# A change to a kernel

A Trainium2 kernel in raw Bass. Each change is traced through the code before it is run; then its result is given, and at the end why.

## The inputs

From the reference program:

~~~python
D_MODEL = 1024
BATCH = 1
SEQ = 128
DEPTH = 1
DEC_BATCH = 1
DEC_SEQ = 256
PAST_LEN = 128
GRID_W = 64
POOL_WIDTH = 512
POOL_GROUPS = 4
POOL_GROUP_DIM = POOL_WIDTH // POOL_GROUPS
POOL_WINDOWS = (2, 4, 8, 16)
MLSTM_HEADS = 4
MLSTM_HEAD_DIM = 128
MLSTM_WIDTH = MLSTM_HEADS * MLSTM_HEAD_DIM
MIX_WIDTH = POOL_WIDTH + MLSTM_WIDTH
N_DIR = 2
GATE_COLS = N_DIR * 2 * MLSTM_HEADS
IN_COLS = POOL_WIDTH + 4 * MLSTM_WIDTH + GATE_COLS
CHUNK = 64
N_EXPERTS = 64
TOP_K = 6
N_EXPERT_GROUPS = 8
TOPK_GROUPS = 4
EXPERT_DIM = 256
SHARED_DIM = 256
ROUTED_SCALE = 2.5
N_MOD = 6
EPS = 1e-6
kernel_name = "hybrid_pool_mlstm_moe_flow_step"
_drawn_inputs = setup_inputs
def setup_inputs(seed: int = 0) -> dict:
    key = jax.random.key(seed)
    ks = jax.random.split(key, 26)
    D = D_MODEL
    H, Dh = MLSTM_HEADS, MLSTM_HEAD_DIM
    def nrm(k, shape, s):
        return jax.random.normal(k, shape, jnp.float32) * s
    def gain(k):
        return 1.0 + nrm(k, (DEPTH, D), 0.05)
    b_i = nrm(ks[0], (DEPTH, N_DIR, 1, H), 0.1)
    b_f = 3.0 + 3.0 * jax.random.uniform(ks[1], (DEPTH, N_DIR, 1, H), jnp.float32)
    return {
        "x_prompt": nrm(ks[2], (BATCH, SEQ, D), 1.0),
        "x_sample": nrm(ks[3], (DEC_BATCH, DEC_SEQ, D), 1.0),
        "state_C": nrm(ks[4], (DEC_BATCH, DEPTH, N_DIR, H, Dh, Dh), 0.3),
        "state_n": nrm(ks[5], (DEC_BATCH, DEPTH, N_DIR, H, Dh), 0.3),
        "state_m": nrm(ks[6], (DEC_BATCH, DEPTH, N_DIR, H), 1.0),
        "c": nrm(ks[7], (DEC_BATCH, D), 1.0),
        "c_ctx": nrm(ks[8], (D,), 1.0),
        "w_ada": nrm(ks[9], (DEPTH, D, N_MOD * D), 0.5 * D ** -0.5),
        "b_ada": nrm(ks[10], (DEPTH, N_MOD * D), 0.1),
        "g_pre_mix": gain(ks[11]),
        "w_in": nrm(ks[12], (DEPTH, D, IN_COLS), D ** -0.5),
        "b_gate": jnp.concatenate([b_i, b_f], axis=2),
        "w_pool": nrm(ks[13], (DEPTH, POOL_GROUPS, POOL_GROUP_DIM, POOL_GROUP_DIM), POOL_GROUP_DIM ** -0.5),
        "pool_scale": 1.0 + nrm(ks[14], (DEPTH, POOL_WIDTH), 0.1),
        "w_out": nrm(ks[15], (DEPTH, MIX_WIDTH, D), MIX_WIDTH ** -0.5),
        "g_post_mix": gain(ks[16]),
        "g_pre_ffn": gain(ks[17]),
        "w_router": nrm(ks[18], (DEPTH, D, N_EXPERTS), D ** -0.5),
        "b_router": nrm(ks[19], (DEPTH, N_EXPERTS), 0.01),
        "w_expert_gu": nrm(ks[20], (DEPTH, N_EXPERTS, D, 2 * EXPERT_DIM), D ** -0.5),
        "w_expert_down": nrm(ks[21], (DEPTH, N_EXPERTS, EXPERT_DIM, D), EXPERT_DIM ** -0.5),
        "w_shared_gu": nrm(ks[22], (DEPTH, D, 2 * SHARED_DIM), D ** -0.5),
        "w_shared_down": nrm(ks[23], (DEPTH, SHARED_DIM, D), SHARED_DIM ** -0.5),
        "g_post_ffn": gain(ks[24]),
    }
def setup_inputs(seed=0):
    import zlib
    import numpy as np
    out = dict(_drawn_inputs(seed))
    spreads = {}
    factors = {'g_post_ffn': 4.048}
    for name, (base, spread) in spreads.items():
        noise = np.random.default_rng([zlib.crc32(name.encode()), seed]).standard_normal(out[name].shape)
        drawn = base * np.exp(spread * noise) if base else spread * noise
        out[name] = __import__('jax').numpy.asarray(drawn.astype(out[name].dtype))
    for name, factor in factors.items():
        out[name] = (out[name] * factor).astype(out[name].dtype)
    return out
~~~

## The kernel

This version passes the check below. Parts that the changes do not touch are left out, as marked.

~~~python
from contextlib import ExitStack
import numpy as np
import concourse.bass as bass
from concourse import mybir
P = 128
D = 1024
NC = D // P
T_CTX, T_LAT = 128, 256
T = T_CTX + T_LAT
NT = T // P
GRID_W = 64
WINDOWS = (2, 4, 8, 16)
# ... lines 13 to 17 left out
NE = 64
# ... lines 19 to 28 left out
ROUNDS = T // CAP - 1
N_OVER = (T * TOPK) // (CAP + 1) + 1
N_OVER += N_OVER % 2
N_TAB = NE + N_OVER + 2
MAIN_PAIRS = NE // 2
OVER_PAIRS = N_OVER // 2
# ... lines 35 to 40 left out
AX = mybir.AxisListType
C_IDENT = 0
# ... lines 43 to 75 left out
    def __init__(self, engine, semaphore, count=0):
        self.engine, self.semaphore, self.count = engine, semaphore, count
    def add(self, instruction):
        instruction.then_inc(self.semaphore, 1)
        self.count = self.count + 1
    def wait(self):
        self.engine.wait_ge(self.semaphore, self.count)
    def link(self, instruction):
        self.add(instruction)
        self.wait()
def build_layer(nc, t_in, t_out):
    with ExitStack() as ctx:
        cursor = [(nc.sbuf_base + 31) // 32 * 32]
        def at(name, shape, offset, dt=F32):
            return nc.alloc_sbuf_tensor_at(name, shape, dt, offset=offset)
        def place(name, shape, dt=F32):
            n = int(np.prod(shape[1:])) * 4
            n = (n + 31) // 32 * 32
            o = cursor[0]
            cursor[0] += n
            return nc.alloc_sbuf_tensor_at(name, shape, dt, offset=o)
        def region(nbytes):
            o = cursor[0]
            cursor[0] += nbytes
            return o
        def sem(name):
            return ctx.enter_context(nc.semaphore(name))
        w_gu, w_dn, w_lo, tail = [], [], [], []
        for s in range(SLOTS):
            w_lo.append(at(f"w_lo{s}", [P, NC, 2 * F], cursor[0], F32R))
            w_gu.append(place(f"w_gu{s}", [P, NC, 2 * F]))
            tail.append(cursor[0])
            w_dn.append(place(f"w_dn{s}", [P, 2, D]))
        x = place("x", [P, NT, D])
        tT_lo = at("tT_lo", [P, NC, T], cursor[0], F32R)
        hT = place("hT", [P, NC, T])
        w_hi = [at(f"w_hi{k}", [P, NC // 2, MW], tail[k], F32R) for k in range(2)]
# ... lines 113 to 118 stand in the diff
        small = place("small", [P, 48])
        scT = place("scT", [P, NC, 32])
        table_e = place("table_e", [1, N_TAB + 2], I32)
        BC = region(24576)
        Z = region(49152)
        assert cursor[0] <= nc.sbuf_usable_end, (cursor[0], nc.sbuf_usable_end)
        ident = const[:, C_IDENT:C_IDENT + P]
        tri = const[:, C_TRI:C_TRI + P]
        ones = const[:, C_ONES:C_ONES + P]
        iota = const[:, C_IOTA:C_IOTA + NE]
        def mask(d):
            return const[:, C_MASK + d * P:C_MASK + (d + 1) * P]
        xn = at("xn", [P, NT, D], BC)
        g_in = at("g_in", [36, T], BC)
        g_lf = at("g_lf", [36, T], BC + 1536)
        g_t = at("g_t", [36, T], BC + 3072)
        g_b = at("g_b", [36, T], BC + 4608)
        g_u = at("g_u", [36, T], BC + 6144)
        g_mx = at("g_mx", [36, T], BC + 7680)
        em = [at("em0", [P, NT, P], BC), at("em1", [P, NT, P], BC + 9280)]
        nd = [at("nd0", [P, NT, DV], BC + 6144), at("nd1", [P, NT, DV], BC + 7712)]
        kw = [at("kw0", [P, DH], BC + 10816), at("kw1", [P, DH], BC + 11328)]
        wgp = at("wgp", [P, NC, 100], BC + 12288)
        wgs = at("wgs", [P, NC, 16], BC + 15488)
        e_t = [at("e0", [P, 4, P], BC + 15104), at("e1", [P, 4, P], BC + 17152)]
        p_t = [at("p0", [P, 4, P], BC + 19200), at("p1", [P, 4, P], BC + 21248)]
        dT = [at("dT0", [P, T], BC + 15104), at("dT1", [P, T], BC + 17152)]
        w_pool = at("w_pool", [P, len(WINDOWS), P], BC + 21248)
        g_nat = at("g_nat", [36, 3, T], BC + 15104)
        bc = at("bc", [P, 6, D], BC)
        hgT = at("hgT", [P, NC, P], BC)
        y_hi = at("y_hi", [P, D], BC + 4096, F32R)
        y_lo = at("y_lo", [P, D], BC + 8192, F32R)
        sil = at("sil", [P, F], BC + 12288)
# ... lines 153 to 163 stand in the diff
        hsum = at("hsum", [P, NT, MW], Z)
        o_tok = at("o_tok", [P, NT, MW], Z + 6144)
        qT = at("qT", [P, H, T], Z + 12288)
        kT = at("kT", [P, H, T], Z + 18432)
        v1 = at("v1", [P, NT, H, DV], Z + 24576)
        k_tok = at("k_tok", [P, MW], Z + 30784)
        poolm = at("poolm", [P, len(WINDOWS), T_CTX + 2 * T_LAT], Z + 32832)
        c0n = at("c0n", [P, 2 * H, DV], Z + 43072)
        gT = at("gT", [P, 3, NT, 2 * H], Z + 47200)
        emT = at("emT", [P, NT, 2 * H], Z + 47488)
        modT = at("modT", [P, 2, NC, 2], Z + 47584)
        h_hi = at("h_hi", [P, NT, NC, P], Z, F32R)
        h_lo = at("h_lo", [P, NT, NC, P], Z + 12288, F32R)
        junk = at("junk", [P, D], Z + 36864)
        tn = at("tn", [P, D], Z + 24576)
        hp = at("hp", [P, NC, P], Z + 28672)
        hg = at("hg", [P, 2, 512], Z + 32768)
        f_acc = at("f_acc", [P, NT, D], Z + 36864)
        R = Z + 32768
# ... lines 183 to 187 left out
        top2 = at("top2", [P, NT * NG, 8], Z + 24576)
        gext = at("gext", [P, NT, NG + 4], Z + 25344)
        gout = at("gout", [P, NT, NG + 4], Z + 25536)
        best = at("best", [P, NT, 8], Z + 25728)
        flags = at("flags", [NE, ROUNDS, NE], Z + 26112)
        index = at("index", [NE, ROUNDS, NE], Z + 27392)
        match = at("match", [NE, ROUNDS, NE], Z + 28672)
        match2 = at("match2", [NE, ROUNDS, NE], Z + 29952)
        items = at("items", [NE, 8], Z + 31232)
        diag_e = at("diag_e", [NE, NE], Z + 31264)
        diag_r = at("diag_r", [NE, NE], Z + 31520)
        sum_sq = small[:, 0:3]
        rstd = small[:, 3:6]
# ... lines 201 to 210 left out
        psum = ctx.enter_context(nc.psum_tensor("psum", [P, 8 * 512], F32))
        def bank(b, a=0, z=512):
            return psum[:, 512 * b + a:512 * b + z]
        x_in, ct_in, const_in = sem("x_in"), sem("ct_in"), sem("const_in")
        rows_in, gate_in, pool_in = sem("rows_in"), sem("gate_in"), sem("pool_in")
        state_in, router_in, grow2_in = sem("state_in"), sem("router_in"), sem("grow2_in")
        gu_in = [sem(f"gu_in{s}") for s in range(SLOTS)]
        dn_in = [sem(f"dn_in{s}") for s in range(SLOTS)]
        gu_used = [sem(f"gu_used{s}") for s in range(SLOTS)]
        dn_used = [sem(f"dn_used{s}") for s in range(SLOTS)]
        out_sem, m_out = sem("out_sem"), sem("m_out")
        dve_own, act_own = sem("dve_own"), sem("act_own")
        zeroed, sc_ready, sq_ready, xn_ready = sem("zeroed"), sem("sc_ready"), sem("sq_ready"), sem("xn_ready")
        xT_done, mod_ready, modT_done, modT_ready = (
            sem("xT_done"), sem("mod_ready"), sem("modT_done"), sem("modT_ready"))
        mod_a_ready, h1_act, h1_dve = sem("mod_a_ready"), sem("h1_act"), sem("h1_dve")
        wgp_ready, gates_done, gates_read, z_done, z_act, z_dve = (
            sem("wgp_ready"), sem("gates_done"), sem("gates_read"), sem("z_done"), sem("z_act"), sem("z_dve"))
        abs_ready, soft_ready, scans_ready, w_ready, nat_ready = (
            sem("abs_ready"), sem("soft_ready"), sem("scans_ready"), sem("w_ready"), sem("nat_ready"))
        gT_done, gT_ready, em_ready, ktok_done, ktok_ready = (
            sem("gT_done"), sem("gT_ready"), sem("em_ready"), sem("ktok_done"), sem("ktok_ready"))
        w_hi_ready, w_lo_ready, half_used = sem("w_hi_ready"), sem("w_lo_ready"), sem("half_used")
        th_ready, tl_ready, mhi_ready = sem("th_ready"), sem("tl_ready"), sem("mhi_ready")
        dT_done, dT_ready, yp_done, yp_ready = sem("dT_done"), sem("dT_ready"), sem("yp_done"), sem("yp_ready")
        st_done, nm_done, masked, e_ready, p_ready = (
            sem("st_done"), sem("nm_done"), sem("masked"), sem("e_ready"), sem("p_ready"))
        pv_read = sem("pv_read")
        pv_done, nd_ready, unit_ready, kw_ready, c_ready = (
            sem("pv_done"), sem("nd_ready"), sem("unit_ready"), sem("kw_ready"), sem("c_ready"))
        yml_ready, mT_done, mT_ready, bc_done, bc_ready, mods_final = (
            sem("yml_ready"), sem("mT_done"), sem("mT_ready"), sem("bc_done"), sem("bc_ready"), sem("mods_final"))
        wo_done, msq, tn_ready, x1_ready, xsq, hp_ready, hi_ready, lo_ready = (
            sem("wo_done"), sem("msq"), sem("tn_ready"), sem("x1_ready"), sem("xsq"), sem("hp_ready"),
            sem("hi_ready"), sem("lo_ready"))
        h2T_done, h2T_ready = sem("h2T_done"), sem("h2T_ready")
        logit_done, prob_ready, emask_ready, pos_done, item_ready, tab_done, tab_ready = (
            sem("logit_done"), sem("prob_ready"), sem("emask_ready"), sem("pos_done"), sem("item_ready"),
            sem("tab_done"), sem("tab_ready"))
        sh_gu_done = sem("sh_gu_done")
        silu_ready, a_ready, aT_done, actT_ready = (
# ... lines 252 to 258 stand in the diff
        w_in = t_in["w_in"][0].rearrange("(c p) n -> p c n", p=P)
        w_out = t_in["w_out"][0].rearrange("(c p) n -> p c n", p=P)
        w_sgu = t_in["w_shared_gu"][0].rearrange("(p c) n -> p c n", c=NC)
        w_sdn = t_in["w_shared_down"][0].rearrange("(p j) n -> p j n", j=2)
        w_egu = t_in["w_expert_gu"][0].rearrange("e (p c) n -> e p c n", c=NC)
        w_edn = t_in["w_expert_down"][0].rearrange("e (p j) n -> e p j n", j=2)
        COL = {"u": 0, "q": MW, "k": 2 * MW, "v": 3 * MW, "o": 4 * MW}
        order = ["a0", "a1", "a2", "a3", "q", "a4", "a5", "k", "a6", "a7", "v", "a8", "a9", "o", "u",
                 "w0", "w1", "a10", "a11", "s"]
        chunk = {name: i for i, name in enumerate(order)}
        PRE = len(order) // SLOTS
# ... lines 270 to 307 left out
        def low(engine, k):
# ... lines 309 to 312 left out
            engine.tensor_tensor(w_lo[s][:, cs, :], w_gu[s][:, cs, :], w_hi[half][:, :, :].bitcast(F32), ALU.subtract)\
# ... lines 314 to 350 left out
        def _(sp):
# ... lines 352 to 377 left out
            n_pairs = sp.value_load(table_e[0:1, N_TAB:N_TAB + 1], min_val=0, max_val=OVER_PAIRS)
            def over_pair(jj, q):
                for half in range(2):
                    s = 2 * q + half
                    e = sp.value_load(table_e[0:1, bass.ds(jj * 4 + (NE + s), 1)], min_val=0, max_val=NE - 1)
# ... lines 383 to 388 left out
            with sp.If(n_pairs > 0):
                over_pair(0, 0)
            with sp.Else():
                sp.nop()
            with sp.If(n_pairs > 1):
                over_pair(0, 1)
                with sp.Fori(1, OVER_PAIRS // 2) as jj:
                    for q in range(2):
                        with sp.If(jj * 2 + q < n_pairs):
                            over_pair(jj, q)
                        with sp.Else():
                            sp.nop()
            with sp.Else():
                sp.nop()
# ... lines 403 to 409 left out
        def _(a):
            own = Chain(a, act_own)
            a.wait_ge(zeroed, 1)
# ... lines 413 to 572 left out
            def sh_silu(i):
# ... lines 574 to 577 left out
                if i:
                    a.wait_ge(a_ready, i)
# ... lines 580 to 611 left out
            def hg_evac(p):
                for n in range(2):
                    a.wait_ge(gathered, p * 2 + (n + 1))
                    a.activation(hg[:, n, :], bank(n), ACT.Copy).then_inc(hg_ready, 1)
            def hgT_evac(p):
                for n in range(2):
                    a.wait_ge(hgT_done, p * 2 + (n + 1))
                    a.activation(hgT[:, 4 * n:4 * n + 4, :].rearrange("p c s -> p (c s)"), bank(n), ACT.Copy)\
                        .then_inc(hgT_ready, 1)
            def pair(it, q):
# ... lines 622 to 624 left out
                a.wait_ge(a_ready, p + NT)
# ... lines 626 to 633 left out
            with a.Fori(0, MAIN_PAIRS // 2) as it:
# ... lines 635 to 637 left out
            n_pairs = a.value_load(table_e[0:1, N_TAB:N_TAB + 1], min_val=0, max_val=OVER_PAIRS)
            with a.If(n_pairs > 0):
                pair(MAIN_PAIRS // 2, 0)
            with a.Else():
                a.nop()
            with a.If(n_pairs > 1):
                pair(MAIN_PAIRS // 2, 1)
                with a.Fori(1, OVER_PAIRS // 2) as jj:
                    for q in range(2):
                        with a.If(jj * 2 + q < n_pairs):
                            pair(jj + MAIN_PAIRS // 2, q)
                        with a.Else():
                            a.nop()
            with a.Else():
                a.nop()
            last = n_pairs * 6 + (6 * MAIN_PAIRS + 6)
            own.link(a.activation(sum_sq2[:, 0:1], eps, ACT.Sqrt))
            for i in range(NT):
                a.wait_ge(f_added, last + (2 * i + 2))
                own.link(a.activation(hp[:, :, :].rearrange("p c q -> p (c q)"), f_acc[:, i, :], ACT.Square, accum_out=sum_sq[:, i:i + 1]))
# ... lines 658 to 660 left out
        def _(v):
# ... lines 662 to 665 left out
            v.memset(eps, EPS).then_inc(zeroed, 1)
            own.add(v.memset(modrow[:, :, :], 0.0))
            v.memset(grow[:, :, :, :], 0.0).then_inc(zeroed, 1)
# ... lines 669 to 672 left out
            own.link(v.reciprocal(rstd, sum_sq))
            for i in range(NT):
                v.tensor_scalar(xn[:, i, :], x[:, i, :], rstd[:, i:i + 1], None, ALU.mult).then_inc(xn_ready, 1)
# ... lines 676 to 682 left out
            def one_plus(i, g):
                return v.scalar_tensor_tensor(modrow[:, i:i + 2, :], modrow[:, i:i + 2, :], 1.0, grow[:, g, :, :],
                                              ALU.add, ALU.mult)
# ... lines 686 to 697 left out
            for c in range(NC // 2):
                for m, (lo, hi) in enumerate(((0, T_CTX), (T_CTX, T))):
                    v.tensor_scalar(hT[:, c, lo:hi], psum[:, T * c + lo:T * c + hi], modT[:, 1, c, m:m + 1],
                                    modT[:, 0, c, m:m + 1], ALU.mult, ALU.add).then_inc(h1_dve, 1)
            low(v, 0)
            for half in range(2):
# ... lines 704 to 706 left out
                v.tensor_tensor(tT_lo[:, cs, :], hT[:, cs, :], tT_hi[half][:, :, :].bitcast(F32), ALU.subtract)\
# ... lines 708 to 717 left out
            v.scalar_tensor_tensor(g_t[:, :], g_lf[:, :], -1.0, g_lf[:, :], ALU.mult, ALU.max).then_inc(abs_ready, 1)
            own.link(v.tensor_scalar(g_lf[:, :], g_lf[:, :], 0.0, None, ALU.min))
            v.wait_ge(soft_ready, 1)
            own.link(v.tensor_tensor(g_lf[:, :], g_lf[:, :], g_t[:, :], ALU.subtract))
# ... lines 722 to 725 left out
            own.link(v.tensor_tensor(g_u[:, :], g_in[:, :], g_b[:, :], ALU.subtract))
# ... lines 727 to 729 left out
            own.add(v.tensor_scalar(g_lf[:, :], g_mx[:, :], -1.0, None, ALU.mult))
# ... lines 731 to 749 left out
            v.tensor_tensor(modrow[:, 4:6, :], modrow[:, 4:6, :], grow[:, 1, :, :], ALU.mult).then_inc(mods_final, 1)
            one_plus(8, 2).then_inc(mods_final, 1)
# ... lines 752 to 754 left out
            def outputs(n):
# ... lines 756 to 763 left out
                own.link(v.scalar_tensor_tensor(den, raw, -1.0, raw, ALU.mult, ALU.max))
                own.link(v.tensor_tensor(den, den, emT[:, :, row:row + 1].rearrange("p i o -> p (i o)"), ALU.max))
                own.link(v.reciprocal(rden, den))
                for i in range(NT):
                    dst = hsum[:, i, DH * h:DH * (h + 1)]
                    if d == 0:
                        ins = v.tensor_scalar(dst, t[:, i, 0:DH], rden[:, i:i + 1], None, ALU.mult)
                    else:
                        ins = v.scalar_tensor_tensor(dst, t[:, i, 0:DH], rden[:, i:i + 1], dst, ALU.mult, ALU.add)
# ... lines 773 to 785 left out
            def probabilities(n):
# ... lines 787 to 794 left out
                own.add(v.tensor_tensor(p_t[n % 2][:, 0:cut, :], e_t[n % 2][:, 0:cut, :],
                                        bank(sa, 0, P * cut).rearrange("p (b t) -> p b t", b=cut), ALU.mult))
                v.tensor_tensor(p_t[n % 2][:, cut:4, :], e_t[n % 2][:, cut:4, :],
                                rest.rearrange("p (b t) -> p b t", b=4 - cut), ALU.mult).then_inc(p_ready, 1)
# ... lines 799 to 808 left out
            for i in range(NT):
                v.tensor_tensor(hsum[:, i, :], hsum[:, i, :], o_tok[:, i, :], ALU.mult).then_inc(yml_ready, 1)
            for i in range(NT):
                v.wait_ge(mhi_ready, i + 1)
                v.tensor_tensor(tT_lo[:, 4:8, P * i:P * i + P], bank(6 + i % 2).rearrange("p (h t) -> p h t", h=H),
                                tT_hi[1][:, :, P * i:P * i + P].bitcast(F32), ALU.subtract).then_inc(mT_ready, 1)
            def bcast(k, i):
                return bc[:, k + 3 * (i > 0), :]
            def mix_normed(i):
                v.wait_ge(msq, i + 1)
                own.link(v.reciprocal(rstd[:, i:i + 1], sum_sq[:, i:i + 1]))
# ... lines 820 to 822 left out
                v.scalar_tensor_tensor(tn[:, :], bank(2 * i, 0, 1024), rstd[:, i:i + 1], bcast(0, i), ALU.mult, ALU.mult)\
                    .then_inc(tn_ready, 1)
            def modulated(i):
# ... lines 826 to 833 left out
                own.link(v.scalar_tensor_tensor(flat, x[:, i, :].rearrange("p (q c) -> p q c", c=NC), rstd2[:, i:i + 1],
                                                bcast(1, i).rearrange("p (q c) -> p q c", c=NC), ALU.mult, ALU.mult))
                v.tensor_tensor(flat, flat, bcast(2, i).rearrange("p (q c) -> p q c", c=NC), ALU.add).then_inc(hp_ready, 1)
            def residual(i):
                v.wait_ge(tn_ready, i + 1)
                v.tensor_tensor(x[:, i, :], x[:, i, :], tn[:, :], ALU.add).then_inc(x1_ready, 1)
            def low_part(i):
                v.wait_ge(hi_ready, i + 1)
                v.tensor_tensor(h_lo[:, i, :, :], hp[:, :, :], h_hi[:, i, :, :].bitcast(F32), ALU.subtract)\
# ... lines 843 to 858 left out
            def sh_a(i):
# ... lines 860 to 862 left out
                v.tensor_tensor(act[:, :, :].rearrange("s j q -> s q j"), sil[:, :].rearrange("s (q j) -> s q j", j=2),
                                bank(SH_BANK[i], F, 2 * F).rearrange("s (q j) -> s q j", j=2), ALU.mult)\
                    .then_inc(a_ready, 1)
# ... lines 866 to 887 left out
            own.link(v.tensor_scalar(gext[:, :, 0:NG], gsel, BIG, NEG, ALU.mult, ALU.add))
            for i in range(NT):
                own.add(v.tensor_tensor(ext[:, i, 0:NE].rearrange("p (g e) -> p g e", g=NG),
                                        biased[:, i, :].rearrange("p (g e) -> p g e", g=NG),
                                        gsel[:, i, :].unsqueeze(2).broadcast_to([P, NG, NE // NG]), ALU.mult))
# ... lines 893 to 905 left out
            v.tensor_scalar(emask[:, :, :], chosen[:, :, 0:NE], 3 * NEG, None, ALU.is_equal).then_inc(emask_ready, 1)
            v.wait_ge(emask_ready, 1)
            def f_first(i):
                if i == 0:
                    v.wait_ge(out_sem, 32)
                for n in range(2):
# ... lines 912 to 915 left out
                    v.tensor_copy(f_acc[:, i, 512 * n:512 * (n + 1)], bank(5 + n)).then_inc(f_added, 1)
            sh_a(1)
            v.wait_ge(grow2_in, 32)
            v.tensor_tensor(modrow[:, 10:12, :], modrow[:, 10:12, :], grow[:, 0, :, :], ALU.mult).then_inc(grow2_ready, 1)
            own.link(v.tensor_tensor(comb[:, :, :], s_prob[:, :, :], emask[:, :, :], ALU.mult))
            own.link(v.tensor_reduce(wsum, comb[:, :, :], AX.X, ALU.add))
            own.link(v.reciprocal(wsum, wsum))
            for i in range(NT):
                own.add(v.tensor_scalar(comb[:, i, :], comb[:, i, :], wsum[:, i:i + 1], ROUTED_SCALE, ALU.mult, ALU.mult))
            own.wait()
            own.link(v.tensor_copy(comb2[:, :, :, 0], comb[:, :, :]))
            own.link(v.tensor_tensor(comb2[:, :, :, 1], comb[:, :, :], comb2[:, :, :, 0].bitcast(F32), ALU.subtract))
            v.wait_ge(pos_done, 1)
            ranks = bank(3, 0, NT * NE).rearrange("p (i e) -> p i e", i=NT)
            own.link(v.scalar_tensor_tensor(posm[:, :, :], ranks, 1.0, emask[:, :, :], ALU.add, ALU.mult))
            own.link(v.tensor_scalar(posm[:, :, :], posm[:, :, :], -1.0, None, ALU.add))
            own.add(v.tensor_copy(table_e[0:1, 0:NE], const[0:1, C_IOTA:C_IOTA + NE]))
            own.add(v.memset(rank0[:, 0:NE], 0.0))
            own.wait()
            def make_onehot(p, par):
# ... lines 936 to 942 stand in the diff
                                              rank0[:, bass.ds(item, 1)], posm[:, i, bass.ds(e, 1)], ALU.add, ALU.is_equal)
# ... lines 944 to 960 stand in the diff
            own.wait()
            fl = flags[:, :, :].rearrange("p r e -> p (r e)")
            ix = index[:, :, :].rearrange("p r e -> p (r e)")
            own.link(v.tensor_tensor_scan(ix, fl, fl, 0.0, ALU.add, ALU.bypass))
            mt = match[:, :, :].rearrange("p r e -> p (r e)")
            own.link(v.scalar_tensor_tensor(mt, ix, const[0:NE, C_RANK:C_RANK + 1], fl, ALU.is_equal, ALU.mult))
            own.link(v.tensor_tensor(match2[:, :, :], match[:, :, :],
                                     const[0:NE, C_IOTA:C_IOTA + NE].unsqueeze(1).broadcast_to([NE, ROUNDS, NE]), ALU.mult))
            own.link(v.tensor_reduce(items[:, 0:1], match2[:, :, :].rearrange("p r e -> p (r e)"), AX.X, ALU.add))
            own.link(v.tensor_tensor(match2[:, :, :], match[:, :, :],
                                     const[0:NE, C_ROUND:C_END].unsqueeze(2).broadcast_to([NE, ROUNDS, NE]), ALU.mult))
            own.link(v.tensor_reduce(items[:, 1:2], match2[:, :, :].rearrange("p r e -> p (r e)"), AX.X, ALU.add))
            own.link(v.tensor_scalar(items[:, 1:2], items[:, 1:2], FAR, None, ALU.add))
            own.add(v.tensor_scalar(diag_e[:, :], ident[0:NE, 0:NE], items[:, 0:1], None, ALU.mult))
            v.tensor_scalar(diag_r[:, :], ident[0:NE, 0:NE], items[:, 1:2], None, ALU.mult).then_inc(item_ready, 1)
            v.wait_ge(tab_done, 1)
            own.add(v.tensor_copy(table_e[0:1, NE:N_TAB], bank(4, 0, N_TAB - NE)[0:1, :]))
            own.add(v.tensor_copy(rank0[:, NE:N_TAB], bank(4, NE, NE + N_TAB - NE)))
# ... lines 979 to 984 stand in the diff
            f_first(2)
            count0 = own.count
# ... lines 987 to 993 stand in the diff
                v.wait_ge(wsl_ready, p * 2 + 2)
# ... lines 995 to 1004 stand in the diff
            def f_add(p, parts=range(6)):
                for c in parts:
                    i, n = divmod(c, 2)
                    v.wait_ge(f_done, p * 6 + (5 + c + 1))
                    v.wait_ge(f_added, p * 6 + (c + 1))
                    dst = f_acc[:, i, 512 * n:512 * (n + 1)]
                    v.tensor_tensor(dst, dst, bank(5 + n), ALU.add).then_inc(f_added, 1)
            with v.Fori(0, MAIN_PAIRS // 2) as it:
                for q in range(2):
                    pair(it, q)
            n_pairs = v.value_load(table_e[0:1, N_TAB:N_TAB + 1], min_val=0, max_val=OVER_PAIRS)
            with v.If(n_pairs > 0):
                pair(MAIN_PAIRS // 2, 0)
            with v.Else():
                v.nop()
            with v.If(n_pairs > 1):
                pair(MAIN_PAIRS // 2, 1)
                with v.Fori(1, OVER_PAIRS // 2) as jj:
                    for q in range(2):
                        with v.If(jj * 2 + q < n_pairs):
                            pair(jj + MAIN_PAIRS // 2, q)
                        with v.Else():
                            v.nop()
            with v.Else():
                v.nop()
            own.count = n_pairs * STEPS + (count0 + STEPS * MAIN_PAIRS)
            last = n_pairs + MAIN_PAIRS
# ... lines 1032 to 1042 stand in the diff
            gated(0)
            f_add(last, range(2, 4))
            result(0)
            gated(1)
            f_add(last, range(4, 6))
            result(1)
            gated(2)
            result(2)
        @block.gpsimd
        def _(g):
            g.wait_ge(zeroed, 2)
            ada_rows = t_in["b_ada"][0].rearrange("(i j x) -> j i x", i=12, j=4)
# ... lines 1055 to 1061 left out
                for d in range(2):
                    g.dma_start(b_gate[32 * d:32 * d + H, :], t_in["b_gate"][0, d].rearrange("g h -> h g"))\
                        .then_inc(gate_in, 16)
                    g.dma_start(m0[32 * d:32 * d + H, :], t_in["state_m"][0, 0, d].rearrange("(h o) -> h o", o=1))\
                        .then_inc(gate_in, 16)
            g.wait_ge(w_lo_ready, 1)
            for k in range(1, 12):
                low(g, k)
            g.wait_ge(th_ready, 3)
            g.tensor_tensor(tT_lo[:, 0:4, :], hT[:, 0:4, :], tT_hi[0][:, :, :].bitcast(F32), ALU.subtract).then_inc(tl_ready, 1)
            low(g, 12)
            low(g, 13)
# ... lines 1074 to 1083 stand in the diff
                n = chunk[f"a{i}"]
                s = n % SLOTS
                if i == 0:
                    t.wait_ge(sc_ready, 1)
                t.wait_ge(gu_in[s], 16 * (n // SLOTS + 1))
                b = 6 + i % 2
                if i >= 4:
                    t.wait_ge(mod_ready, max(i - 1, 4))
                for c in range(NC):
                    for j in range(4):
                        ins = t.matmul(bank(b, P * (i % 4), P * (i % 4) + P)[32 * j:32 * j + 32, :],
                                       scT[:, c, :], w_gu[s][:, c, P * j:P * j + P],
# ... lines 1096 to 1100 left out
            for i in range(NT):
                t.wait_ge(xn_ready, i + 1)
                for c in range(NC):
                    ins = t.transpose(psum[:, T * c + P * i:T * c + P * i + P], xn[:, i, P * c:P * c + P], ident)
# ... lines 1105 to 1108 left out
            for i in range(4):
                ins = t.matmul(bank(6, P + 8 * i, P + 8 * i + 8), modrow[:, i, :],
                               ident.rearrange("p (j r) -> p j r", j=4)[:, :, 0:2], start=True, stop=True)
# ... lines 1112 to 1148 left out
            for w in "qkvou":
# ... lines 1150 to 1156 left out
                if w == "v":
                    t.wait_ge(w_ready, 2)
                    t.wait_ge(nat_ready, 9)
                    for a_ in range(3):
                        for tile in range(NT):
                            col = T + 24 * a_ + 8 * tile
                            ins = t.matmul(bank(1, col, col + 2 * H), g_nat[:, a_, P * tile:P * tile + P],
                                           ident[0:36, 0:64].rearrange("p (d r) -> p d r", d=2)[:, :, 0:H],
# ... lines 1165 to 1170 left out
            for h in range(H):
                ins = t.transpose(bank(0, DH * h, DH * (h + 1)), kT[:, h, 0:P], ident)
# ... lines 1173 to 1244 left out
            for i in range(NT):
# ... lines 1246 to 1251 left out
                for h in range(H):
                    ins = t.transpose(bank(6 + i % 2, P * h, P * h + P), hsum[:, i, DH * h:DH * (h + 1)], ident)
                ins.then_inc(mT_done, 1)
            BC_ROWS = ((4, 0), (8, 0), (6, 0), (4, 1), (8, 1), (6, 1))
            def row_over_partitions(i, m, b):
                for j in range(4):
                    row = 32 * j + m
                    ins = t.matmul(bank(b, P * j, P * j + P), ident[:, row:row + 1].broadcast_to([P, P]),
                                   modrow[:, i, :], start=True, stop=True)
                return ins
            def rows_over_partitions(first, m, b):
                row_over_partitions(first, m, b)
                return row_over_partitions(first + 1, m, b + 1)
            t.wait_ge(mods_final, 2)
# ... lines 1266 to 1282 left out
            def tokens_T(i):
                t.wait_ge(hp_ready, i + 1)
                for c in range(NC):
                    ins = t.transpose(bank(2 * i, P * c, P * c + P), hp[:, c, :], ident)
# ... lines 1287 to 1296 left out
            def transposes(count):
                t.wait_ge(a_ready, count)
                for j in range(2):
                    ins = t.transpose(bank(7, P * j, P * j + P), act[:, j, :], ident)
# ... lines 1301 to 1329 left out
            t.wait_ge(emask_ready, 1)
            for i in range(NT):
                for k in range(i + 1):
                    t.matmul(bank(3, NE * i, NE * (i + 1)), tri if k == i else ones, emask[:, k, :],
                             start=(k == 0), stop=(k == i))
            for k in range(NT):
                ins = t.matmul(bank(3, NT * NE, NT * NE + NE), ones, emask[:, k, :], start=(k == 0), stop=(k == 2))
            ins.then_inc(pos_done, 1)
            t.wait_ge(prob_ready, 1)
            sh_down(0)
            transposes(2)
# ... lines 1341 to 1350 stand in the diff
                    i, part = every[k]
                    ins = t.matmul(bank(n), onehot[par][:, i, :], part[:, i, 4 * n:4 * n + 4, :],
                                   start=(k == 0), stop=(k == len(every) - 1))
                if every[k] == every[-1]:
                    ins.then_inc(gathered, 1)
            def gathered_T(p, n):
                t.wait_ge(hg_ready, p * 2 + (n + 1))
# ... lines 1358 to 1376 stand in the diff
                    for half, s in enumerate(slots):
                        rows = slice(CAP * half, CAP * (half + 1))
                        ins = t.matmul(bank(2)[rows, :], hgT[:, c, rows], w_gu[s][:, c, :],
                                       start=(c == 0), stop=(c == NC - 1), tile_position=(0, CAP * half))
# ... lines 1381 to 1407 stand in the diff
                for n in range(2):
                    for j in range(2):
                        for half, s in enumerate(slots):
                            rows = slice(CAP * half, CAP * (half + 1))
                            ins = t.matmul(bank(3 + n)[rows, :], actT[:, j, rows], w_dn[s][:, j, 512 * n:512 * (n + 1)],
                                           start=(j == 0), stop=(j == 1), tile_position=(0, CAP * half))
                            if n == 1 and j == 1:
                                ins.then_inc(dn_used[s], 1)
            t.wait_ge(hi_ready, NT)
# ... lines 1417 to 1423 stand in the diff
                gathered_T(0, n)
            t.wait_ge(item_ready, 1)
            t.matmul(bank(4, 0, NE), ones[0:NE, :], diag_e[:, :], start=True, stop=True)
            t.matmul(bank(4, NE, 2 * NE), ones[0:NE, :], diag_r[:, :], start=True, stop=True).then_inc(tab_done, 1)
            with t.Fori(0, MAIN_PAIRS // 2) as it:
                for q in range(2):
# ... lines 1430 to 1435 stand in the diff
                t.nop()
            with t.If(n_pairs > 1):
                pair(MAIN_PAIRS // 2, 1)
                with t.Fori(1, OVER_PAIRS // 2) as jj:
                    for q in range(2):
                        with t.If(jj * 2 + q < n_pairs):
                            pair(jj + MAIN_PAIRS // 2, q)
                        with t.Else():
# ... lines 1444 to 1461 stand in the diff
_OUTS = [(1, T_CTX, D), (1, T_LAT, D), (1, 1, 2, H, DH, DH), (1, 1, 2, H, DH), (1, 1, 2, H)]
def kernel(**inputs):
    import concourse.bacc as _bacc
    from concourse.bass_utils import run_bass_kernel_spmd as _run
    nc = _bacc.Bacc("TRN2", target_bir_lowering=False, num_devices=1)
    arrays, t_in = {}, {}
    for name in _INS:
        arrays[f"in_{name}"] = np.ascontiguousarray(inputs[name])
    arrays["in_shape_constants"] = shape_constants()
    arrays["in_pool_constants"] = pool_constants()
    for key, a in arrays.items():
# ... lines 1473 to 1477 left out
~~~

## The check

Each version is built for the chip and then run in the instruction-level simulator with its race detector on. The run must end, and the outputs must be finite and agree with the reference within bounds. A version can fail by a data race, a semaphore race, a deadlock, NaN or inf, wrong values, a read of memory that it has not written, or a refusal by the build. The simulator fills memory that was never written with NaN and refuses most reads of bytes that still belong to an earlier tile.

## Change 1, to the kernel above

~~~diff
--- before.py
+++ after.py
@@ -113,6 +113,7 @@
         tT_hi = [at(f"tT_hi{k}", [P, NC // 2, T], tail[2 + k], F32R) for k in range(2)]
         const = place("const", [P, C_END])
         modrow = place("modrow", [P, 12, P])
+        ident_w = at("ident_w", [P, NT, P + 4], cursor[0] + 1024, F32R)
         grow = place("grow", [P, 3, 2, P])
         w_router = place("w_router", [P, NC, NE])
         b_router = place("b_router", [P, NE])
@@ -153,11 +154,10 @@
         act = at("act", [P, 2, P], BC + 13312)
         actT = at("actT", [P, 2, P], BC + 14336)
         onehot = [at("onehot0", [P, NT, P], BC + 15360, F32R), at("onehot1", [P, NT, P], BC + 16896, F32R)]
-        onehotT = at("onehotT", [P, T], BC + 18432, F32R)
+        onehotT = [at("onehotT0", [P, NT, P], BC + 18432, F32R), at("onehotT1", [P, NT, P], Z + 24576, F32R)]
         posm = at("posm", [P, NT, NE], BC + 19968)
         comb = at("comb", [P, NT, NE], BC + 20736)
         comb2 = at("comb2", [P, NT, NE, 2], BC + 21984, F32R)
-        cpair = at("cpair", [P, NT, 4], BC + 23520, F32R)
         wsl = at("wsl", [P, 2], BC + 21536)
         rank0 = at("rank0", [P, N_TAB], BC + 21568)
         u_tok = at("u_tok", [P, NT, MW], Z)
@@ -252,7 +252,7 @@
             sem("silu_ready"), sem("a_ready"), sem("aT_done"), sem("actT_ready"))
         f_done, f_added = sem("f_done"), sem("f_added")
         oh_ready, gathered, hg_ready, wsl_ready = sem("oh_ready"), sem("gathered"), sem("hg_ready"), sem("wsl_ready")
-        wsl_done, hgT_done, hgT_ready = sem("wsl_done"), sem("hgT_done"), sem("hgT_ready")
+        hgT_done, hgT_ready, ident_ready = sem("hgT_done"), sem("hgT_ready"), sem("ident_ready")
         ohT_done, ohT_ready, yhi_ready, y_ready = sem("ohT_done"), sem("ohT_ready"), sem("yhi_ready"), sem("y_ready")
         grow2_ready, gf_done, fsq, y_out = sem("grow2_ready"), sem("gf_done"), sem("fsq"), sem("y_out")
         w_ada = t_in["w_ada"][0].rearrange("(p c) n -> p c n", c=NC)
@@ -936,7 +936,7 @@
                 for half in range(2):
                     item = p * 2 + half
                     e = v.value_load(table_e[0:1, bass.ds(item, 1)], min_val=0, max_val=NE - 1)
-                    own.add(v.tensor_copy(cpair[:, :, 2 * half:2 * half + 2],
+                    own.add(v.tensor_copy(ident_w[:, :, P + 2 * half:P + 2 * half + 2],
                                           comb2[:, :, bass.ds(e, 1), :].rearrange("p i o w -> p i (o w)")))
                     for i in range(NT):
                         ins = v.tensor_scalar(onehot[par][:, i, CAP * half:CAP * (half + 1)], iota,
@@ -944,17 +944,19 @@
                         if (half, i) != (1, NT - 1):
                             own.add(ins)
                 ins.then_inc(oh_ready, 1)
-            def slot_weights(p, par):
-                v.wait_ge(wsl_done, p + 1)
+            def onehot_T(p, par):
+                v.wait_ge(ohT_done, p + 1)
+                tiles = bank(2, 0, (P + 4) * NT).rearrange("p (i x) -> p i x", i=NT)
+                v.tensor_copy(onehotT[par][:, :, :], tiles[:, :, 0:P]).then_inc(ohT_ready, 1)
                 for half in range(2):
                     q = slice(CAP * half, CAP * (half + 1))
-                    two = bank(7, 500 + 2 * half, 502 + 2 * half)
-                    v.tensor_reduce(wsl[q, par:par + 1], two[q, :], AX.X, ALU.add).then_inc(wsl_ready, 1)
+                    v.tensor_reduce(wsl[q, par:par + 1], tiles[q, :, P + 2 * half:P + 2 * half + 2], AX.XY, ALU.add)\
+                        .then_inc(wsl_ready, 1)
             f_first(0)
             sh_a(2)
             make_onehot(0, 0)
             f_first(1)
-            slot_weights(0, 0)
+            onehot_T(0, 0)
             counts = bank(3, NT * NE, NT * NE + NE)[0:NE, :]
             for r in range(ROUNDS):
                 own.add(v.tensor_scalar(flags[:, r, :], counts, float(CAP * (r + 1)), None, ALU.is_gt))
@@ -979,6 +981,10 @@
             own.link(v.tensor_scalar(match[0:1, 0, 0:OVER_PAIRS], const[0:1, C_IOTA:C_IOTA + OVER_PAIRS], 2.0,
                                      index[0:1, ROUNDS - 1, NE - 1:NE], ALU.mult, ALU.is_lt))
             own.link(v.tensor_reduce(items[0:1, 2:3], match[0:1, 0, 0:OVER_PAIRS], AX.X, ALU.add))
+            by_parity = match[0:1, 0, 0:OVER_PAIRS + OVER_PAIRS % 2].rearrange("p (n two) -> p two n", two=2)
+            own.link(v.tensor_reduce(items[0:1, 3:5], by_parity, AX.X, ALU.add))
+            own.link(v.tensor_tensor(items[0:1, 3:4], items[0:1, 3:4], items[0:1, 4:5], ALU.subtract))
+            own.link(v.tensor_copy(table_e[0:1, N_TAB + 1:N_TAB + 2], items[0:1, 3:4]))
             v.tensor_copy(table_e[0:1, N_TAB:N_TAB + 1], items[0:1, 2:3]).then_inc(tab_ready, 1)
             v.wait_ge(tab_ready, 1)
             own.wait()
@@ -987,7 +993,7 @@
             def pair(it, q):
                 p = it * 2 + q
                 own.count = it * (2 * STEPS) + (count0 + q * STEPS)
-                v.wait_ge(wsl_done, p + 1)
+                v.wait_ge(ohT_done, p + 1)
                 make_onehot(p + 1, (q + 1) % 2)
                 v.wait_ge(silu_ready, p + (NT + 1))
                 v.wait_ge(aT_done, p + NT)
@@ -995,10 +1001,8 @@
                 v.scalar_tensor_tensor(act[:, :, :].rearrange("s j q -> s q j"), sil[:, :].rearrange("s (q j) -> s q j", j=2),
                                        wsl[:, q:q + 1], bank(2, F, 2 * F).rearrange("s (q j) -> s q j", j=2),
                                        ALU.mult, ALU.mult).then_inc(a_ready, 1)
-                slot_weights(p + 1, (q + 1) % 2)
                 f_add(p)
-                v.wait_ge(ohT_done, p + 1)
-                v.tensor_copy(onehotT[:, :], bank(2, 0, T)).then_inc(ohT_ready, 1)
+                onehot_T(p + 1, (q + 1) % 2)
                 v.wait_ge(yhi_ready, p + 1)
                 v.wait_ge(y_ready, p + 1)
                 v.tensor_tensor(y_lo[:, :], bank(3, 0, 1024), y_hi[:, :].bitcast(F32), ALU.subtract).then_inc(y_ready, 1)
@@ -1032,11 +1036,11 @@
             def gated(i):
                 v.wait_ge(gf_done, 1 if i == 0 else 2)
                 v.wait_ge(f_added, last * 6 + (2 * i + 8))
-                own.link(v.tensor_tensor(tn[:, :], f_acc[:, i, :], bank(0 if i == 0 else 2, 0, 1024), ALU.mult))
+                own.link(v.tensor_tensor(hg[:, :, :].rearrange("p n x -> p (n x)"), f_acc[:, i, :], bank(0 if i == 0 else 2, 0, 1024), ALU.mult))
             def result(i):
                 v.wait_ge(fsq, i + 1)
                 own.link(v.reciprocal(rstd[:, i:i + 1], sum_sq[:, i:i + 1]))
-                v.scalar_tensor_tensor(x[:, i, :], tn[:, :], rstd[:, i:i + 1], x[:, i, :], ALU.mult, ALU.add)\
+                v.scalar_tensor_tensor(x[:, i, :], hg[:, :, :].rearrange("p n x -> p (n x)"), rstd[:, i:i + 1], x[:, i, :], ALU.mult, ALU.add)\
                     .then_inc(y_out, 1)
                 v.wait_ge(y_out, i + 1)
             f_add(last, range(0, 2))
@@ -1074,10 +1078,13 @@
             g.wait_ge(hp_ready, NT)
             g.memset(y_hi[:, :].bitcast(F32), 0.0).then_inc(zeroed, 1)
             g.memset(y_lo[:, :].bitcast(F32), 0.0).then_inc(zeroed, 1)
-            g.wait_ge(zeroed, 4)
-            g.memset(onehotT[:, :].bitcast(F32), 0.0).then_inc(ohT_ready, 1)
-            g.wait_ge(ohT_ready, 1)
-            g.nop().then_inc(y_ready, 1)
+            g.wait_ge(mods_final, 2)
+            for i in range(NT):
+                g.tensor_copy(ident_w[:, i, 0:P], ident).then_inc(zeroed, 1)
+            g.wait_ge(zeroed, 4 + NT)
+            g.nop().then_inc(ident_ready, 1)
+            g.wait_ge(emask_ready, 1)
+            g.memset(onehotT[1][:, :, :].bitcast(F32), 0.0).then_inc(y_ready, 1)
         @block.tensor
         def _(t):
             def ada(i):
@@ -1341,10 +1348,11 @@
             sh_down(1)
             transposes(3)
             sh_down(2)
-            def slot_weights(p, par):
+            def onehot_T(par):
                 for i in range(NT):
-                    ins = t.matmul(bank(7, 500, 504), onehot[par][:, i, :], cpair[:, i, :], start=(i == 0), stop=(i == NT - 1))
-                ins.then_inc(wsl_done, 1)
+                    ins = t.matmul(bank(2, (P + 4) * i, (P + 4) * (i + 1)), onehot[par][:, i, :], ident_w[:, i, :],
+                                   start=True, stop=True)
+                ins.then_inc(ohT_done, 1)
             def gather(par, n, parts):
                 every = [(i, part) for i in range(NT) for part in (h_hi, h_lo)]
                 for k in parts:
@@ -1358,19 +1366,18 @@
                 for c in range(4):
                     ins = t.transpose(bank(n, P * c, P * c + P), hg[:, n, P * c:P * c + P], ident)
                 ins.then_inc(hgT_done, 1)
-            def combine(p, c):
+            def combine(p, c, par):
                 i, n = divmod(c, 2)
                 t.wait_ge(f_added, p * 6 + (c + 5))
                 for part in (y_hi, y_lo):
-                    ins = t.matmul(bank(5 + n), onehotT[:, P * i:P * i + P], part[:, 512 * n:512 * (n + 1)],
+                    ins = t.matmul(bank(5 + n), onehotT[par][:, i, :], part[:, 512 * n:512 * (n + 1)],
                                    start=(part is y_hi), stop=(part is y_lo))
                 ins.then_inc(f_done, 1)
             def pair(it, q):
                 p = it * 2 + q
                 slots = (2 * q, 2 * q + 1)
                 t.wait_ge(hgT_ready, p * 2 + 2)
-                t.wait_ge(a_ready, p + NT)
-                t.wait_ge(ohT_ready, p + 1)
+                t.wait_ge(wsl_ready, p * 2 + 2)
                 for s in slots:
                     t.wait_ge(gu_in[s], it * 16 + 16 * (PRE + 1))
                 for c in range(NC):
@@ -1381,27 +1388,22 @@
                         if c == NC - 1:
                             ins.then_inc(gu_used[s], 1)
                 t.wait_ge(oh_ready, p + 2)
-                t.wait_ge(wsl_ready, p * 2 + 2)
                 nxt = (q + 1) % 2
-                slot_weights(p + 1, nxt)
                 t.wait_ge(y_ready, p + 1)
                 gather(nxt, 0, (0, 1, 2))
-                combine(p, 0)
+                combine(p, 0, nxt)
                 gather(nxt, 0, (3, 4, 5))
-                combine(p, 1)
+                combine(p, 1, nxt)
                 gather(nxt, 1, (0, 1, 2))
-                combine(p, 2)
+                combine(p, 2, nxt)
                 gather(nxt, 1, (3, 4, 5))
-                combine(p, 3)
-                t.wait_ge(wsl_ready, p * 2 + 4)
+                combine(p, 3, nxt)
                 transposes(p + (NT + 1))
-                combine(p, 4)
+                combine(p, 4, nxt)
                 gathered_T(p + 1, 0)
-                combine(p, 5)
+                combine(p, 5, nxt)
                 gathered_T(p + 1, 1)
-                for i in range(NT):
-                    ins = t.transpose(bank(2, P * i, P * i + P), onehot[q][:, i, :].bitcast(F32), ident)
-                ins.then_inc(ohT_done, 1)
+                onehot_T(nxt)
                 t.wait_ge(actT_ready, p + (NT + 1))
                 for s in slots:
                     t.wait_ge(dn_in[s], it * 16 + 16 * (1 + dn_base(s)))
@@ -1417,7 +1419,8 @@
             t.wait_ge(lo_ready, NT)
             t.wait_ge(oh_ready, 1)
             t.wait_ge(a_ready, 2)
-            slot_weights(0, 0)
+            t.wait_ge(ident_ready, 1)
+            onehot_T(0)
             for n in range(2):
                 gather(0, n, range(6))
             for n in range(2):
@@ -1430,6 +1433,7 @@
                     pair(it, q)
             t.wait_ge(tab_ready, 1)
             n_pairs = t.value_load(table_e[0:1, N_TAB:N_TAB + 1], min_val=0, max_val=OVER_PAIRS)
+            odd = t.value_load(table_e[0:1, N_TAB + 1:N_TAB + 2], min_val=0, max_val=1)
             with t.If(n_pairs > 0):
                 pair(MAIN_PAIRS // 2, 0)
             with t.Else():
@@ -1444,18 +1448,26 @@
                             t.nop()
             with t.Else():
                 t.nop()
+            def last_outputs(par, parts):
+                for c in parts:
+                    combine(n_pairs + MAIN_PAIRS, c, par)
             t.wait_ge(grow2_ready, 1)
             t.wait_ge(hgT_ready, n_pairs * 2 + (2 * MAIN_PAIRS + 2))
             row_over_partitions(10, 0, 0)
             row_over_partitions(11, 0, 1).then_inc(gf_done, 1)
+            t.wait_ge(wsl_ready, n_pairs * 2 + (2 * MAIN_PAIRS + 2))
+            row_over_partitions(10, 1, 2)
             t.wait_ge(ohT_ready, n_pairs + (MAIN_PAIRS + 1))
-            row_over_partitions(10, 1, 2)
             t.wait_ge(y_ready, n_pairs + (MAIN_PAIRS + 1))
-            for c in range(2):
-                combine(n_pairs + MAIN_PAIRS, c)
+            with t.If(odd > 0):
+                last_outputs(0, range(0, 2))
+            with t.Else():
+                last_outputs(1, range(0, 2))
             row_over_partitions(11, 1, 3).then_inc(gf_done, 1)
-            for c in range(2, 6):
-                combine(n_pairs + MAIN_PAIRS, c)
+            with t.If(odd > 0):
+                last_outputs(0, range(2, 6))
+            with t.Else():
+                last_outputs(1, range(2, 6))
 _INS = ["x_prompt", "x_sample", "state_C", "state_n", "state_m", "c", "c_ctx", "w_ada", "b_ada", "g_pre_mix", "w_in",
         "b_gate", "w_pool", "pool_scale", "w_out", "g_post_mix", "g_pre_ffn", "w_router", "b_router", "w_expert_gu",
         "w_expert_down", "w_shared_gu", "w_shared_down", "g_post_ffn"]
~~~

### Trace

**Step 1. The diff in order.**
- `ident_w` [P, 3, 132] F32R is laid at `grow`+1024.
- `onehotT` becomes two buffers: BC+18432 and Z+24576. `cpair` goes.
- `wsl_done` goes, `ident_ready` comes.
- `make_onehot` copies weight pairs into `ident_w[:, :, 128:132]`.
- DVE `slot_weights` becomes `onehot_T`: wait `ohT_done`, copy bank 2 to `onehotT[par]`, reduce weights into `wsl`.
- A parity flag goes to `table_e[N_TAB+1]`.
- DVE `pair` waits `ohT_done` p+1, and calls `onehot_T` after `f_add`.
- `gated` and `result` use `hg` instead of `tn`.
- GpSimd fills `ident_w`, signals `ident_ready`, then zeroes `onehotT[1]` and signals `y_ready`.
- PE `onehot_T` writes bank 2, `combine` takes a parity, waits change, the tail branches on `odd`.

**Step 2. Bytes of `ident_w`.** Its size is 3·132·4 = 1584, so it spans `grow`+1024 to +2608. `grow` has 3072 bytes: `grow[:,0]` is 0..1024, `grow[:,1]` up to 2048, `grow[:,2]` up to 3072. Does it overwrite live gains? The reads of parts 1 and 2 both raise `mods_final`, and GpSimd waits `mods_final` 2. DVE writes its columns later than those reads, and behind its own `own.link` waits on DVE instructions issued after them. The late gain is read as `grow[:, 0, :, :]`, outside the overlap. Its DMA is left out.

**Step 3. Who fills `ident_w`.** GpSimd writes columns 0:128 of three tiles, raising `zeroed` from 4 to 7, and `g.wait_ge(zeroed, 4 + NT)` covers all three before `ident_ready`. DVE writes columns 128:132, bytes disjoint from those. PE waits `oh_ready` 1 and `ident_ready` 1 before `onehot_T(0)`. GpSimd touches SBUF only. Both sources are written before the first read.

**Step 4. Bytes of `onehotT[1]`.** It spans Z+24576 to Z+26112. Underneath lie `top2`, `gext`, `gout` and `best` (ending Z+25824); `flags` begins exactly at Z+26112. Can the memset hit router scratch in use? It waits `emask_ready` 1, raised by the DVE instruction that ends the selection; the printed later DVE lines use `comb`, `wsum`, `posm`, not these. `tn` overlaps too, but its mixing uses precede `hp_ready`, and its late use moved to `hg`. `h_lo` ends at Z+24576. `wsum` and `chosen` have unseen addresses.

**Step 5. The new matmul.** `onehot[par][:, i, :]` gives 128 slots, `ident_w[:, i, :]` 132 columns: the output is [128, 132], F32R on both sides, at columns 0, 132, 264 of bank 2. Total 396 of 512. Does `start=True` three times in one bank destroy anything? The Trainium skill says the flag clears written bits and not data, and none of these groups accumulates further. Columns 0:128 are the transposed one-hot, 128:132 the weights per tile. The DVE reduce takes [64, 3, 2] over XY, which sums tiles and hi/lo parts, as the old accumulation plus X reduce did.

**Step 6. Prologue.** Could PE overwrite bank 2 while a shared-expert result is being read? `transposes(3)` precedes it and waits `a_ready` 3, so all `sh_a` reads are over, and `silu` precedes each. DVE after `f_first(1)` waits `ohT_done` 1; PE reaches it after `sh_down(2)`, whose needs DVE has already served. Then `ohT_ready` = 1, `wsl_ready` = 2.

**Step 7. Pair 0.** PE waits `wsl_ready` 2, then writes gate/up in bank 2: both reduces have read it. It waits `oh_ready` 2, then `y_ready` 1 from the memset. GpSimd reached that memset only after `zeroed` 7, so `y_hi` and `y_lo` are zero. `combine(0, c, 1)` reads zeroed `onehotT[1]`. `transposes(4)` waits `a_ready` 4, so DVE has finished `bank(2, F, 2F)`, and before that the silu. Then `onehot_T(1)` writes bank 2 and `ohT_done` = 2. DVE waits 2 and overwrites `onehotT[1]`.

**Step 8. Is that overwrite safe?** The Trainium skill has matmuls completing in program order; `ohT_done` p+2 sits after all six combines of pair p on PE. So the reads of `onehotT[nxt]` are over. The memset is ordered as well, through `y_ready`.

**Step 9. Middle pair, p = 7 (q = 1).** `combine` uses nxt = 0; the outputs belong to pair 6, parity 0. DVE wrote `onehotT[0]` for pair 6 in pair 5; PE's wait for `wsl_ready` 16 is later still. `make_onehot(8, 0)` overwrites `onehot[0]` and `ident_w`: the last readers of `onehot[0]` are gather and `onehot_T` for pair 6, and the last of `ident_w` is `onehot_T` for pair 7, giving `ohT_done` 8; DVE waits 8. The `wsl[:, 1]` read follows DVE's printed wait `wsl_ready` 16.

**Step 10. Removed waits.** The old `a_ready` p+NT at pair start is covered by `transposes` in the preceding pair. The old `ohT_ready` p+1 is implied, since `wsl_ready` increments come after the copy on DVE. The old `wsl_ready` 2p+4 guarded weight columns in bank 7, now unused. Does the moved DVE call form a cycle? PE needs only `a_ready`, `hg_ready` and `f_added` to reach `onehot_T(nxt)`; DVE supplies its `act` and `f_add` first. No cycle. `STEPS` counts only `own.add`, whose number is unchanged per pair.

**Step 11. Parity.** N_OVER = 2304//65 + 1 = 36, OVER_PAIRS = 18, N_TAB = 102, so index 103 fits `table_e` (104). `by_parity` is [1, 2, 9], reduced to two items. Even places minus odd places is 1 exactly for odd `n_pairs`. The copy is linked before `tab_ready`. With 32 main pairs, the last pair has parity 0 for odd `n_pairs`, else 1: the branches match. Both raise `f_done` equally.

**Step 12. Tail.** After N pairs `wsl_ready` = 2N+2, `ohT_ready` = N+1, `y_ready` = N+1, equal to the waits. `row_over_partitions(10, 1, 2)` writes bank 2 after the final reduce; bank 3 is written after `y_ready`. Could `gated(0)` overwrite `hg` while PE still transposes it? `gf_done` 1 follows PE's wait for the last `hgT_ready`, which follows those transposes. `result` then reads the same flat view of `hg`, and `y_out` orders its reuse. Scalar engine's final scratch is `hp`, elsewhere.

**Step 13. Weighing.** Nothing printed leads to a failure. The riskiest access is `onehotT[1]` in router and `tn` space: `g.wait_ge(emask_ready, 1)` and `ohT_done` close it. The residual risk is in unseen addresses and the left-out Scalar lines. A pass is forecast.

Verdict before the run: it passes the check (chance of passing: 85 in 100).

### Result

The version passed the check.

## Why change 1 passed

A near version failed with a data race:

~~~text
PsumBankConflict: PSUM bank conflict (core 0): PE WRITE(psum) and the earlier DVE READ(psum) both use PSUM bank 2, partitions 0-31, and nothing orders them: the earlier instruction is DVE instruction #914 and engine PE is only synchronized with DVE instructions through #913.
Prior Instruction I-2082 : DVE TensorReduce out=[dt.float32@wsl_114_set+1:[[2, 64], [1, 1]]] in=[dt.float32@psum_set+1152:[[4096, 64], [132, 3], [1, 2]]] op=AluOpType.add axis=AxisListType.XY  update:S[wsl_ready]++1
[cut]
~~~

From that version to this one:

~~~diff
--- before.py
+++ after.py
@@ -1378,5 +1378,4 @@
                 slots = (2 * q, 2 * q + 1)
                 t.wait_ge(hgT_ready, p * 2 + 2)
-                t.wait_ge(ohT_ready, p + 1)
                 t.wait_ge(wsl_ready, p * 2 + 2)
                 for s in slots:
@@ -1457,6 +1456,7 @@
             row_over_partitions(10, 0, 0)
             row_over_partitions(11, 0, 1).then_inc(gf_done, 1)
+            t.wait_ge(wsl_ready, n_pairs * 2 + (2 * MAIN_PAIRS + 2))
+            row_over_partitions(10, 1, 2)
             t.wait_ge(ohT_ready, n_pairs + (MAIN_PAIRS + 1))
-            row_over_partitions(10, 1, 2)
             t.wait_ge(y_ready, n_pairs + (MAIN_PAIRS + 1))
             with t.If(odd > 0):
~~~

The easiest place to break is the reuse of PSUM bank 2 in the tail. DVE `onehot_T` reads bank 2 three times: one `tensor_copy`, which raises `ohT_ready`, then two `tensor_reduce`, each raising `wsl_ready`. The `ohT_ready` count therefore covers only the copy. This version puts `t.wait_ge(wsl_ready, n_pairs * 2 + (2 * MAIN_PAIRS + 2))` before `row_over_partitions(10, 1, 2)`. With N pairs that is 2N+2, which is every increment of the prologue and N calls, so both last reduces have finished.

The near version waited only for `ohT_ready` there. Its message says PE is synchronized with DVE through #913, while #914 is a reduce over `psum_set+1152`: bank 2, column 128, 64 partitions, the first half's weights. #913 is likely the copy and the PE write likely `row_over_partitions(10, 1, 2)`; the message names neither. The output `wsl_114_set+1` is parity 1.

Inside `pair`, both versions wait `wsl_ready` p*2+2 before writing bank 2. Dropping `ohT_ready` there is harmless, because the copy precedes the reduces on DVE's in-order queue.

The deciding rule comes from the message and the Trainium skill's PSUM page alike: two engines on one bank and quadrant must be ordered, whatever the columns.

On a chip. No chip run of this version is shown, and a pass in the simulator leaves that open.

The trace in hindsight. The forecast was right. Step 12 decided it: it placed the bank 2 row write "after the final reduce", with `wsl_ready` = 2N+2, exactly the ordering the near version lacked. Step 10 correctly found the pair-start `ohT_ready` wait implied by the later `wsl_ready` increments. One sentence of step 10 is too narrow: to reach `onehot_T(nxt)` PE needs more than `a_ready`, `hg_ready` and `f_added`, since it also waits for `hgT_ready`, `wsl_ready`, `gu_in`, `oh_ready` p+2 and `y_ready` p+1. DVE raises its share of these before it waits for `ohT_done` p+2, so the conclusion that there is no cycle stands. Steps 4 and 6 leaned partly on left-out lines: the addresses of `wsum` and `chosen`, the value of `SH_BANK`, and the Scalar engine's work before `a_ready`. Step 2 left the late gain's DMA open. The pass settles those doubts for the simulator only.

To carry over. When one PSUM bank is read by several instructions that raise different semaphores, check that the next writer from another engine waits for the last reader's count, also in the tail after the loop.
